# A change to a kernel

A Trainium2 kernel in raw Bass. Each change is traced through the code before it is run; then its result is given, and at the end why.

## The inputs

From the reference program:

~~~python
D_MODEL = 2048
BATCH = 1
SEQ = 256
DEPTH = 1
MEM_LEN = 256
ROPE_THETA = 500000.0
EPS = 1e-6
Q_BLOCK = 128
NEG = -1e30
NSA_HEADS = 16
NSA_KV_HEADS = 4
NSA_HPG = NSA_HEADS // NSA_KV_HEADS
NSA_DK = 96
NSA_DV = 64
NSA_ROT = NSA_DK // 4
CMP_BLOCK = 32
CMP_STRIDE = 16
SEL_BLOCK = 64
SEL_TOPK = 16
WINDOW = 512
MLA_HEADS = 16
MLA_NOPE = 64
MLA_ROPE = 32
MLA_DV = 64
MLA_Q_RANK = 512
MLA_KV_RANK = 256
XA_HEADS = 4
XA_DIM = 128
D_FF = 4 * D_MODEL
SPLITS = (NSA_HEADS * NSA_DK,
          NSA_KV_HEADS * NSA_DK, NSA_KV_HEADS * NSA_DV,
          NSA_KV_HEADS * NSA_DK, NSA_KV_HEADS * NSA_DV,
          NSA_KV_HEADS * NSA_DK, NSA_KV_HEADS * NSA_DV,
          NSA_HEADS * 3,
          MLA_Q_RANK, MLA_KV_RANK, MLA_ROPE,
          D_MODEL, D_MODEL)
D_IN = (NSA_HEADS * NSA_DK + 3 * NSA_KV_HEADS * (NSA_DK + NSA_DV) + NSA_HEADS * 3
        + MLA_Q_RANK + MLA_KV_RANK + MLA_ROPE + 2 * D_MODEL)
PLE_DIM = 256
HEAD_DIM = 128
ATTN_HEADS = 8
def setup_inputs(seed=0):
    out = dict(first_inputs(seed))
    for name, value in second_inputs(seed + 1).items():
        if name != "x":
            out[name + "_2"] = value
    return out
def setup_inputs(seed=0):
    import zlib
    import numpy as np
    out = dict(_drawn_inputs(seed))
    spreads = {}
    factors = {'g_mix': 7.244,
     'cmp_pos_k': 8.0,
     'cmp_pos_v': 8.0,
     'mla_g_q': 8.0,
     'mla_g_kv': 8.0,
     'g_xattn': 8.0,
     'g_mem': 8.0,
     'g_mlp': 2.667,
     'q_norm_2': 8.0,
     'k_norm_2': 8.0,
     'g_ret_2': 3.051,
     'g_ple_2': 22.522,
     'b_ple_gate_2': 200.0}
    for name, (base, spread) in spreads.items():
        noise = np.random.default_rng([zlib.crc32(name.encode()), seed]).standard_normal(out[name].shape)
        drawn = base * np.exp(spread * noise) if base else spread * noise
        out[name] = __import__('jax').numpy.asarray(drawn.astype(out[name].dtype))
    for name, factor in factors.items():
        out[name] = (out[name] * factor).astype(out[name].dtype)
    return out
~~~

## The kernel

This version passes the check below. Parts that the changes do not touch are left out, as marked.

~~~python
from contextlib import ExitStack
import numpy as np
import concourse.bass as bass
from concourse import mybir
F32 = mybir.dt.float32
F32R = mybir.dt.float32r
BF16 = mybir.dt.bfloat16
ALU = mybir.AluOpType
ACT = mybir.ActivationFunctionType
AX = mybir.AxisListType
ds = bass.ds
P = 128
SEQ = 256
TT = SEQ // P
D = 2048
KT = D // P
COLS = 512
GKT = 4
GSIZE = GKT * COLS
RAW = 4
SPLIT = 2
# ... lines 22 to 37 left out
QKV = O_KR + ROPE
O_GA, O_GB = QKV, QKV + D
# ... lines 40 to 51 left out
CONST = {}
# ... lines 53 to 88 left out
    for name, (at, n) in CONST.items():
# ... lines 90 to 101 left out
    for name, (at, n) in CONST2.items():
        two[:, at:at + n] = np.asarray(parts[name], f32).reshape(P, n)
    return one, two
class Walk:
# ... lines 106 to 108 left out
    def val(self, name, off=0, div=1, mul=1):
        v = (self.n[name] + off) // div * mul
        if self.i is None:
            return v
        assert self.step[name] % div == 0
        return self.i * (self.step[name] // div * mul) + v
# ... lines 115 to 131 left out
def plan_items():
    items = []
    def add(kind, **what):
# ... lines 135 to 145 left out
    for what, kind, g, slot in preps(0):
        last = add("prep", what=what, fam=kind, g=g, slot=slot)
# ... lines 148 to 164 left out
        last = add("prep", what=what, fam="xa", g=0, slot=0)
# ... lines 166 to 169 left out
    for what, kind, g, slot in preps(0):
        last = add("prep", what=what, fam=kind, g=g, slot=slot)
# ... lines 172 to 186 left out
def build(nc, a, out):
# ... lines 188 to 190 left out
    with ctx:
        base = -(-nc.sbuf_base // 64) * 64
        KB = 1024
# ... lines 194 to 196 left out
        raw = sb("raw", [P, RAW, GSIZE], F32, 0)
        whi = sb("whi", [P, SPLIT, GSIZE], F32R, 32 * KB)
        wlo = sb("wlo", [P, SPLIT, GSIZE], F32R, 48 * KB)
        A_AT, B_AT, H_AT, W_AT = 64 * KB, 96 * KB, 128 * KB, 144 * KB
        ahi = sb("ahi", [P, KT, SEQ], F32R, A_AT)
        alo = sb("alo", [P, KT, SEQ], F32R, A_AT + 16 * KB)
        bhi = sb("bhi", [P, KT, SEQ], F32R, B_AT)
        blo = sb("blo", [P, KT, SEQ], F32R, B_AT + 16 * KB)
        h = sb("h", [P, TT, D], F32, H_AT)
        qkv = sb("qkv", [P, TT, QKV], F32, W_AT)
# ... lines 207 to 210 left out
        C_AT = P_AT + 24 * KB
# ... lines 212 to 255 left out
        bple = sb("bple", [P, D], F32, W_AT + 48 * KB)
        pr = sb("pr", [P, TT, D], F32, W_AT + 16 * KB)
        gt = [sb(f"gt{n}", [P, TT, COLS], F32, W_AT + 32 * KB + 4 * KB * n) for n in range(2)]
        gu = [sb(f"gu{n}", [P, TT, COLS], F32, W_AT + 40 * KB + 4 * KB * n) for n in range(2)]
        small = [0]
        def sc(name, shape, dtype=F32, parts=P):
            n = int(np.prod(shape)) * (2 if dtype == BF16 else 4)
            at = C_AT + small[0]
# ... lines 264 to 274 left out
        rstd = sc("rstd", [11, TT])
# ... lines 276 to 293 left out
        def const(name):
            at, n = CONST[name]
            return con[:, at:at + n]
        def const2(name):
            at, n = CONST2[name]
            return con2[:, at:at + n]
        ident = const("ident")
        acc = [ctx.enter_context(nc.psum_tensor(f"acc{s}", [P, 2 * COLS], F32)) for s in range(2)]
        tb = [ctx.enter_context(nc.psum_tensor(f"tb{s}", [P, 2 * COLS], F32)) for s in range(2)]
# ... lines 303 to 308 stand in the diff
            "gfin_in", "con2_in", "ple_in", "out_done", "setup"))
        raw_in = [sem(f"raw_in{s}") for s in range(RAW)]
        w_hi, w_lo, mm_done = sem("w_hi"), sem("w_lo"), sem("mm_done")
        acc_free = [sem(f"acc_free{s}") for s in range(2)]
        turn_ready, turn_hi, turned = sem("turn_ready"), sem("turn_hi"), sem("turned")
        small_ready = sem("small_ready")
        ssq_done, var_ready, rstd_ready = sem("ssq_done"), sem("var_ready"), sem("rstd_ready")
        h_ready = sem("h_ready")
        hid_ready = sem("hid_ready")
        a_link, v_link = sem("a_link"), sem("v_link")
        cmp_t, cmp_pos, cmp_h, cmp_in, cmp_th, cmp_g, cmp_o, cmp_end = map(sem, (
            "cmp_t", "cmp_pos", "cmp_h", "cmp_in", "cmp_th", "cmp_g", "cmp_o", "cmp_end"))
        mla_ready, gsig_ready = sem("mla_ready"), sem("gsig_ready")
        front, prep_done, exp_done = sem("front"), sem("prep_done"), sem("exp_done")
        cmp_mask, cmp_sub, cmp_exp = sem("cmp_mask"), sem("cmp_sub"), sem("cmp_exp")
        cmp_p, cmp_pt, cmp_pts, cmp_pv, cmp_done = map(sem, (
            "cmp_p", "cmp_pt", "cmp_pts", "cmp_pv", "cmp_done"))
        max_done, pt_done, pv_done, o_done = map(sem, ("max_done", "pt_done", "pv_done", "o_done"))
        pts_done, ptv_done = sem("pts_done"), sem("ptv_done")
        qk_var, qk_rstd, qk_ready, r_var, r_rstd, r_ready = map(sem, (
            "qk_var", "qk_rstd", "qk_ready", "r_var", "r_rstd", "r_ready"))
        gate_sig, out_ready, z_rstd = sem("gate_sig"), sem("out_ready"), sem("z_rstd")
        def ktiles(w):
            return w.rearrange("(kt p) n -> p kt n", p=P)
        win, win2 = ktiles(a["w_in"]), ktiles(a["w_in_2"])
        tok = lambda ap: ap.rearrange("(t p) n -> p t n", p=P)
# ... lines 335 to 354 left out
        R_X, R_CQ, R_CKV, R_XA, R_MEM, R_MLP, R_FIN, R_MIX2, R_FFN2, R_PLE = range(10)
        R_Z = 10
        NSSQ = {R_X: 4, R_CQ: 1, R_CKV: 1, R_MEM: 4}
        def elements(g):
            return GKT * (QKV - 8 * COLS) if 4 * 8 <= g < 4 * 9 else GSIZE
        def gain(name):
# ... lines 361 to 366 stand in the diff
        def _(sp):
            w = Walk()
            def load(view, src):
                n = w.n["group"]
                if n >= RAW:
                    sp.wait_ge(w_lo, w.val("group", 1 - RAW))
                sp.dma_start(view(raw[:, n % RAW, :]), src).then_inc(raw_in[n % RAW], 16)
                w.n["group"] += 1
            def group(src, c, kt0, gk=GKT, cols=COLS):
                load(lambda r: r[:, 0:gk * cols].rearrange("p (k n) -> p k n", k=gk),
                     src[:, kt0:kt0 + gk, c:c + cols] if isinstance(c, int) else src[:, kt0:kt0 + gk, ds(c, cols)])
            def chunks(src, c, kt0, kts=KT, cols=COLS):
                for k in range(0, kts, GKT):
                    group(src, c, kt0 + k, min(GKT, kts), cols)
# ... lines 381 to 394 stand in the diff
            for c in range(3):
                group(ktiles(a["mla_w_uq"]), c * COLS, 0)
            for name in ("mla_w_uk", "mla_w_uv"):
                group(ktiles(a[name]), 0, 0, 2, 2 * COLS)
            wna, wml = ktiles(a["w_o_nsa"]), ktiles(a["w_o_mla"])
            def gates(i):
                at, at_a, at_b = i * COLS - COLS, i * COLS + (O_GA - COLS), i * COLS + (O_GB - COLS)
                chunks(win, at_a, 0)
                chunks(wna, at, 0, 8)
                chunks(win, at_b, 0)
                chunks(wml, at, 0, 8)
            w.loop(sp, 4, gates, first=1, group=12)
            w.loop(sp, 2, first=1, body=lambda i: [chunks(ktiles(a["w_out"]), i * 2 * COLS + (j - 2) * COLS, 0) for j in range(2)],
# ... lines 408 to 423 left out
            w.loop(sp, 2, first=1, body=lambda i: [chunks(ktiles(a["w_o_2"]), i * 2 * COLS + (j - 2) * COLS, 0) for j in range(2)],
                   group=8)
            wg, wu, wd = ktiles(a["w_gate_2"]), ktiles(a["w_up_2"]), a["w_down_2"]
            def gud(b, pairs=4):
                for c in range(pairs):
                    chunks(wg, b * 4 * COLS + (c - 4) * COLS, 0)
                    chunks(wu, b * 4 * COLS + (c - 4) * COLS, 0)
                for c in range(4):
                    for k in range(0, 4 * pairs, GKT):
                        rows = wd[ds(b * KT * P + (k - KT) * P, GKT * P), col(c)]
                        load(lambda r: r.rearrange("p (k n) -> p k n", k=GKT),
                             rows.rearrange("(k p) n -> p k n", p=P))
            w.loop(sp, 2, gud, first=1, group=48)
            gud(3, 3)
            for c in range(2):
# ... lines 439 to 451 stand in the diff
                pool.dma_start(grows2[0:4, :], a["mla_g_q"].rearrange("(k p) -> k p", p=P)).then_inc(gains_in, 16)
                pool.dma_start(grows2[4:6, :], a["mla_g_kv"].rearrange("(k p) -> k p", p=P)).then_inc(gains_in, 16)
# ... lines 454 to 459 stand in the diff
                pool.dma_start(w2v[:, :], a["cmp_w2_v"]).then_inc(cmpw_in, 16)
                pool.wait_ge(pv_done, items[calls[0][-1]]["u"] + 1)
                pool.dma_start(h[:, :, :], tok(a["x"])).then_inc(h_in, 16)
                pool.wait_ge(turned, 14)
                pool.dma_start(memt[:, :, :], tok(a["mem"])).then_inc(mem_in, 16)
                pool.wait_ge(pv_done, items[calls[1][-1]]["u"] + 1)
                pool.dma_start(gfin[:, :], a["g_final"].rearrange("(a n) -> a n", a=1).to_broadcast([P, D])
                               ).then_inc(gfin_in, 16)
                pool.wait_ge(mm_done, 249)
                pool.dma_start(con2[:, :], a["const2"]).then_inc(con2_in, 16)
                for n, g in enumerate(("q_norm_2", "k_norm_2")):
                    pool.dma_start(qkg[:, n, :], a[g].rearrange("(a n) -> a n", a=1).to_broadcast([P, D2])
                                   ).then_inc(con2_in, 16)
                pool.wait_ge(turned, N_TURN_O2)
                pool.dma_start(bple[:, :], a["b_ple_gate_2"].rearrange("(a n) -> a n", a=1).to_broadcast([P, D])
                               ).then_inc(ple_in, 16)
                pool.dma_start(pin[:, :, :], tok(a["p_2"])).then_inc(ple_in, 16)
        @block.tensor
        def _(pe):
            w = Walk()
            def turn(srcs, wait=None):
                if wait:
                    wait()
                if w.n["turn"] >= 2:
                    pe.wait_ge(turned, w.val("turn", -1))
                for n, src in enumerate(srcs):
                    last = nc.tensor.transpose(tb[w.n["turn"] % 2][:, n * P:(n + 1) * P], src, ident)
                last.then_inc(turn_ready, 1)
# ... lines 488 to 490 left out
            def products(c, n0, cols, hi, lo, kts, slot, goff, gcols, first, last):
                for k, kt in enumerate(kts):
                    for t in range(TT):
                        o = acc[c % 2][:, t * COLS:t * COLS + cols]
                        tt = slice(t * P, (t + 1) * P)
                        wc = slice(k * gcols + goff, k * gcols + goff + cols)
                        st, sp_ = first and k == 0, last and k == len(kts) - 1
                        nc.tensor.matmul(o, hi[:, kt, tt], whi[:, slot, wc], start=st, stop=False)
                        nc.tensor.matmul(o, hi[:, kt, tt], wlo[:, slot, wc], start=False, stop=False)
                        mm = nc.tensor.matmul(o, lo[:, kt, tt], whi[:, slot, wc], start=False, stop=sp_)
                return mm
            def fresh():
                c = w.n["chunk"]
                if c >= 2:
                    pe.wait_ge(acc_free[c % 2], w.val("chunk", 0, div=2))
            def chunk(hi, lo, kts=KT, kt0=0, cols=COLS, hook=None, need=()):
                groups = max(1, kts // GKT)
                gk = kts // groups
                fresh()
                hooks = hook if isinstance(hook, dict) else {groups // 2: hook} if hook else {}
                for j in range(groups):
                    if j in hooks:
                        hooks[j]()
                    if j in need:
                        pe.wait_ge(turned, w.val("turn", -need[j] if isinstance(need, dict) else 0))
                    pe.wait_ge(w_lo, w.val("group", 1))
                    products(w.n["chunk"], 0, cols, hi, lo, [kt0 + j * gk + k for k in range(gk)],
                             w.n["group"] % SPLIT, 0, cols, j == 0, j == groups - 1).then_inc(mm_done, 1)
                    w.n["group"] += 1
                w.n["chunk"] += 1
            AHEAD = {0: 2, 1: 1, 2: 1, 3: 0}
            def two_chunks(hi, lo, kt0, need=True):
                if need:
                    pe.wait_ge(turned, w.val("turn"))
                pe.wait_ge(w_lo, w.val("group", 1))
                for half in range(2):
                    fresh()
                    mm = products(w.n["chunk"], 0, COLS, hi, lo, [kt0, kt0 + 1], w.n["group"] % SPLIT,
                                  half * COLS, 2 * COLS, True, True)
                    w.n["chunk"] += 1
                mm.then_inc(mm_done, 1)
                w.n["group"] += 1
            def x_turn(n):
                turn(pieces(h, n * COLS), lambda: pe.wait_ge(x_in[n], 16))
            pe.wait_ge(const_in, 16)
            pe.wait_ge(gmix_in, 16)
            nc.tensor.transpose(tb[1][:, 0:KT], grows[0:KT, :], ident[0:KT, 0:KT]).then_inc(setup, 1)
# ... lines 538 to 553 stand in the diff
            nc.tensor.transpose(tb[1][:, 128:142], grows2[0:14, :], ident[0:14, 0:14])
# ... lines 555 to 561 stand in the diff
                pe.wait_ge(small_ready, 5)
                for s, (o, d) in enumerate(((O_KC, DK), (O_VC, DV))):
                    for g in range(KVH):
                        for t in range(TT):
                            n = (g * TT + t) * P
                            last = nc.tensor.transpose(tb[s][0:d, n:n + P],
                                                       qkv[:, t, o + g * d:o + (g + 1) * d], ident)
# ... lines 569 to 635 left out
            def attend(call, ready):
                ms = list(calls[call])
                pe.wait_ge(turned, w.val("turn"))
                c = w.n["chunk"]
                def front_of(m):
# ... lines 641 to 664 left out
                    else:
# ... lines 666 to 669 left out
                        for n in range(2):
# ... lines 671 to 683 left out
                            else:
                                for t in range(TT):
                                    at, nk = t * P, (t + 1) * P
# ... lines 687 to 711 left out
                def end_of(m):
# ... lines 713 to 716 left out
                    at = u % 2 * COLS
# ... lines 718 to 787 left out
            def turn_hid(n):
                def wait():
                    pe.wait_ge(hid_ready, w.val("hid", 1))
# ... lines 791 to 815 left out
            def turn_up(n):
                c = w.n["chunk"] - 1
                turn(pieces(hid1[n % 2], 0),
                     lambda: pe.wait_ge(acc_free[c % 2], w.val("chunk", -1, 2) + 1))
            def gud(pairs=4, first=False, last=False):
                for n in range(pairs):
                    if n == 0 and first:
                        chunk(bhi, blo, hook=lambda: turn_chunk(h, 3, C_O2 + 3), need=AHEAD)
                    else:
                        chunk(bhi, blo, hook=(lambda n=n: turn_up(n - 1)) if n else None)
                    chunk(bhi, blo)
                kts = 4 * pairs
                chunk(ahi, alo, kts, hook=lambda: turn_up(pairs - 1), need=(0, pairs - 1))
                for n in range(1, 4):
# ... lines 830 to 832 left out
                    chunk(ahi, alo, kts,
                          hook=(lambda n=n: turn_chunk(h, n - 1, C_PLE - 4 + n - 1)) if last else None)
            gud(first=True)
            gud()
            gud(3, last=True)
# ... lines 838 to 845 stand in the diff
        @block.scalar
        def _(act):
            w = Walk()
            def conv(n):
                for _ in range(n):
                    g = w.n["group"]
                    if w.i is None and g >= total:
                        return
                    act.wait_ge(raw_in[g % RAW], w.val("group", 0, RAW, 16) + 16)
                    if g >= SPLIT:
                        act.wait_ge(mm_done, w.val("group", 1 - SPLIT))
                    n_ = elements(g) if w.i is None else GSIZE
                    nc.scalar.activation(whi[:, g % SPLIT, 0:n_], raw[:, g % RAW, 0:n_], ACT.Copy).then_inc(w_hi, 1)
                    w.n["group"] += 1
            def block_of(n, hook=None, ev=None, early=False):
                def out():
                    act.wait_ge(mm_done, w.val("used", n))
                    ev()
                hooks = hook if isinstance(hook, dict) else {n // 2: hook} if hook else {}
                for j in range(n + 1):
                    if j in hooks:
                        hooks[j]()
                    if early and j == n - 1:
                        out()
                    if j < n:
                        conv(1)
                if ev and not early:
                    out()
                w.n["used"] += n
                w.n["chunk"] += 1
            def take(dst, func=ACT.Copy, r=None, cols=COLS, src=lambda s: s, by=None):
                if r == R_Z:
                    act.wait_ge(z_rstd, 1)
                elif r is not None:
                    act.wait_ge(rstd_ready, NORMS.index(r) + 1)
                c = w.n["chunk"]
                for t in range(TT):
                    scale = 1.0 if r is None else rstd[:, r, t:t + 1]
                    last = nc.scalar.activation(dst(t), src(acc[c % 2][:, t * COLS:t * COLS + cols]), func, scale=scale)
                last.then_inc(by or acc_free[c % 2], 1)
            def turn(hi, kt0, n=GKT, g=None):
                act.wait_ge(turn_ready, w.val("turn", 1))
# ... lines 888 to 891 left out
                else:
                    for k in range(n):
                        last = nc.scalar.activation(hi[:, kt0 + k, :], src[:, k * SEQ:(k + 1) * SEQ], ACT.Copy,
                                                    scale=g[:, k:k + 1])
                last.then_inc(turn_hi, 1)
                w.n["turn"] += 1
            def square(src, r, t, n):
                if w.n["link"]:
                    act.wait_ge(ssq_done, w.n["link"])
                nc.scalar.activation(junk[:, 0:src.shape[-1]], src, ACT.Square,
                                     accum_out=ssq[:, r, t, n:n + 1]).then_inc(ssq_done, 1)
                w.n["link"] += 1
            def root(r):
                act.wait_ge(var_ready, NORMS.index(r) + 1)
                nc.scalar.activation(rstd[:, r, :], var[:, r, :], ACT.Sqrt).then_inc(rstd_ready, 1)
            def squares(src, r, n):
                for t in range(TT):
                    square(src[:, t, col(n)], r, t, n)
            def h_turn(n, r, g, c, hi):
                turn(hi, 4 * n, g=gain(g)[:, 4 * n:4 * n + 4])
                taken_by(act, c + n)
# ... lines 913 to 931 stand in the diff
            w.loop(act, 2, to_qkv, group=8, chunk=2, used=8)
            def gelu(s):
                d = (DK, DV)[s]
                act.wait_ge(cmp_h, s + 1)
                nc.scalar.activation(hid[0:d, s, 3, 0:NB4], tb[s][0:d, 0:NB4], ACT.Gelu_apprx_tanh).then_inc(cmp_g, 1)
            def latent_squares(o, n, r, c):
                taken_by(act, c - 1)
                taken_by(act, c)
                for t in range(TT):
                    square(qkv[:, t, o:o + n], r, t, 0)
            act.wait_ge(small_ready, 5)
            block_of(4, ev=lambda: take(lambda t: qkv[:, t, col(6)], r=R_X))
            block_of(4, {3: lambda: (gelu(0), gelu(1))}, lambda: take(lambda t: qkv[:, t, col(7)], r=R_X))
            last = QKV - 8 * COLS
            block_of(4, {2: lambda: latent_squares(O_CQ, QR, R_CQ, 7), 3: lambda: turn(chi, 0, 4, gT2[:, 0:4])},
                     ev=lambda: take(lambda t: qkv[:, t, 8 * COLS:QKV], r=R_X, cols=last))
            root(R_CQ)
            block_of(1, ev=lambda: take(lambda t: qm[:, t, col(0)], r=R_CQ))
            block_of(1, lambda: (turn(chi, 4, 2, gT2[:, 4:6]), latent_squares(O_CKV, KVR, R_CKV, 8), root(R_CKV)),
                     ev=lambda: take(lambda t: qm[:, t, col(1)], r=R_CQ))
# ... lines 952 to 956 left out
            def two(dst, r=None, src=lambda s: s):
                act.wait_ge(mm_done, w.val("used", 1))
# ... lines 959 to 966 left out
            def attend(call, between={}):
                for m in [*calls[call], calls[call][-1] + 1]:
                    if m in between:
                        between[m]()
                    if m - 1 in calls[call] and items[m - 1]["kind"] == "attn":
# ... lines 972 to 974 left out
                        nc.scalar.activation(pt[:, p % 2, 0, :], tb[0][:, 0:len(BLOCKS[f]) * P],
                                             ACT.Copy).then_inc(pts_done, 1)
# ... lines 977 to 981 left out
                    if it["kind"] == "prep":
# ... lines 983 to 985 left out
                        scale = d ** -0.5 if it["what"] == "q" and f != "ret" else 1.0
                        act.wait_ge(front, m + 1)
                        nc.scalar.activation((q_ if it["what"] == "q" else k_)[0:d, it["slot"], 0:n],
                                             s[0:d, 0:n], ACT.Copy, scale=scale).then_inc(prep_done, 1)
# ... lines 990 to 992 left out
                    elif it["kind"] == "attn":
# ... lines 994 to 996 left out
                        for n in range(2):
                            for t in range(TT):
                                bs = [b for b, (tq, _) in enumerate(BLOCKS[f]) if tq == t]
                                at, end = bs[0] * P, (bs[-1] + 1) * P
# ... lines 1001 to 1025 left out
            block_of(4, lambda: (xa_turn(2), xa_turn(3), root(R_XA)),
                     ev=lambda: take(lambda t: kvx[:, t, col(0)], r=R_MEM))
# ... lines 1028 to 1060 left out
            act.wait_ge(mm_done, w.val("used"))
# ... lines 1062 to 1084 left out
            def gud(pairs=4, first=False, last=False):
                for n in range(pairs):
                    hook = (lambda: turn(ahi, 4 * (n - 1))) if n else None
                    if n == 0 and first:
                        hook = lambda: (o2_turn(3), root(R_FFN2))
                    block_of(4, hook,
                             lambda: take(lambda t: sg[:, t, :], ACT.Sigmoid, R_FFN2, by=gate_sig))
# ... lines 1092 to 1096 left out
                    block_of(pairs, (lambda: ple_turn(n - 1)) if last else None)
            gud(first=True)
            gud()
            gud(3, last=True)
            two(lambda t, half: pr[:, t, col(half)])
# ... lines 1102 to 1107 stand in the diff
        def _(dve):
            w = Walk()
            V = nc.vector
            def link(ins):
                ins.then_inc(v_link, 1)
                w.n["link"] += 1
            def linked():
                dve.wait_ge(v_link, w.val("link"))
            def conv(n):
                for _ in range(n):
                    g = w.n["group"]
                    if w.i is None and g >= total:
                        return
                    dve.wait_ge(w_hi, w.val("group", 1))
                    n_ = elements(g) if w.i is None else GSIZE
                    V.tensor_tensor(wlo[:, g % SPLIT, 0:n_], raw[:, g % RAW, 0:n_],
                                    whi[:, g % SPLIT, 0:n_].bitcast(F32), ALU.subtract).then_inc(w_lo, 1)
                    w.n["group"] += 1
            def block_of(n, hook=None, ev=None, early=False):
                def out():
                    dve.wait_ge(mm_done, w.val("used", n))
                    c = w.n["chunk"]
                    ev(acc[c % 2], acc_free[c % 2])
                hooks = hook if isinstance(hook, dict) else {n // 2: hook} if hook else {}
                for j in range(n + 1):
                    if j in hooks:
                        hooks[j]()
                    if early and j == n - 1:
                        out()
                    if j < n:
                        conv(1)
                if ev and not early:
                    out()
                w.n["used"] += n
                w.n["chunk"] += 1
            def turn(hi, lo, kt0, n=GKT, g=None):
                dve.wait_ge(turn_hi, w.val("turn", 1))
# ... lines 1145 to 1153 left out
                last.then_inc(turned, 1)
                w.n["turn"] += 1
            def variance(r, size):
                dve.wait_ge(ssq_done, squares_before_end(r))
                n = NSSQ.get(r, 4)
                if n > 1:
                    link(V.tensor_reduce(var[:, r, :], ssq[:, r, :, 0:n], AX.X, ALU.add))
                    linked()
                    src = var[:, r, :]
                else:
                    src = ssq[:, r, :, 0]
                link(V.tensor_scalar(var[:, r, :], src, 1.0 / size, EPS, ALU.mult, ALU.add))
                linked()
                V.reciprocal(var[:, r, :], var[:, r, :]).then_inc(var_ready, 1)
            def add_h(n):
                def ev(s, done):
                    V.tensor_tensor(h[:, :, col(n)], v2(s[:, :]), h[:, :, col(n)], ALU.add).then_inc(done, 1)
                return ev
            def rope(x1, x2, c, s, tmp, by=None):
# ... lines 1173 to 1177 left out
                link(V.tensor_tensor(t3, x2, c, ALU.mult))
                linked()
                V.tensor_tensor(x1, t0, t1, ALU.subtract)
                last = V.tensor_tensor(x2, t2, t3, ALU.add)
                if by is None:
                    link(last)
# ... lines 1184 to 1187 left out
                n = int(np.prod(shape))
                names = " ".join("abc"[:len(shape)])
                return [buf[:, i, 0:n].rearrange(f"p ({names}) -> p {names}", **dict(zip("abc", shape)))
                        for i in range(4)]
# ... lines 1192 to 1202 stand in the diff
            linked()
            V.tensor_tensor(gain("g_mix_2"), gain("g_mix_2"), gain("g_final"), ALU.mult).then_inc(small_ready, 1)
            V.tensor_copy(gT2[:, :], tb[1][:, 128:142]).then_inc(small_ready, 1)
            V.tensor_copy(posT[:, 0, :], tb[1][0:DK, 144:144 + CB]).then_inc(small_ready, 1)
# ... lines 1207 to 1213 stand in the diff
            def key_rope(o, by=None):
                k = qkv[:, :, o:o + KVH * DK].rearrange("p t (h d) -> p t h d", d=DK)
                c_, s_ = (cs[n].unsqueeze(2).to_broadcast([P, TT, KVH, half]) for n in ("cosa", "sina"))
                rope(k[:, :, :, 0:half], k[:, :, :, half:ROTA], c_, s_, scratch(rtmp, TT, KVH, half), by=by)
            def query_rope():
                q = qkv[:, :, 0:HEADS * DK].rearrange("p t (h d) -> p t h d", d=DK)
# ... lines 1220 to 1222 left out
            def with_pos(s):
                x1, x2, d = ((k1T, k2T, DK), (v1T, v2T, DV))[s]
                nblk = SEQ // CS
                dve.wait_ge(cmp_t, s + 1)
                src = tb[s][0:d, :].rearrange("p (c j) -> p c j", j=CS)
                for n, x in enumerate((x1, x2)):
                    pos_ = posT[0:d, s:s + 1, n * CS:(n + 1) * CS].to_broadcast([d, KVH * nblk, CS])
                    V.tensor_tensor(x[:, :, :].rearrange("p g (c j) -> p (g c) j", j=CS), src, pos_,
                                    ALU.add).then_inc(cmp_pos, 1)
# ... lines 1232 to 1260 left out
            def mla_operands(t):
# ... lines 1262 to 1269 left out
                dve.wait_ge(mm_done, 37)
# ... lines 1271 to 1283 left out
            def front_of(m):
# ... lines 1285 to 1296 left out
                elif it["kind"] == "cmp":
# ... lines 1298 to 1304 left out
                    V.tensor_tensor(pc_s[:, :, :, :], sc_, b4("cadd"), ALU.add).then_inc(cmp_mask, 1)
# ... lines 1306 to 1311 left out
                    V.tensor_tensor(pc[:, :, :, 0:NC], pc_s[:, :, :, :], b4("cmul"), ALU.mult).then_inc(cmp_p, 1)
            def middle_of(m):
                it = items[m]
                f, p, u = it.get("fam"), it["p"], it["u"]
                if it["kind"] == "attn":
                    pt = {"xa": probTx, "nsa": probT, "mla": probT}.get(f, probT2)
                    dve.wait_ge(pt_done, it["n"] + 1)
                    V.tensor_copy(pt[:, p % 2, 1, :], tb[0][:, COLS:COLS + len(BLOCKS[f]) * P]).then_inc(ptv_done, 1)
# ... lines 1320 to 1330 left out
            def end_of(m):
                it = items[m]
                if it["kind"] == "cmp":
# ... lines 1334 to 1347 left out
                    at = it["u"] % 2 * COLS
                    linked()
                    g = it["g"]
                    for t in range(TT):
# ... lines 1352 to 1355 left out
                        ins = V.tensor_tensor(o, src, k, ALU.mult)
                    ins.then_inc(o_done, 1)
                elif it["kind"] in ("attn", "ret"):
                    f, u = it["fam"], it["u"]
                    dv = VHEAD[f]
                    at = u % 2 * COLS
# ... lines 1362 to 1379 left out
                    if f == "nsa":
                        link(V.tensor_tensor(o_tmp[:, :, :, :], src, k, ALU.mult))
                        linked()
                        V.tensor_tensor(o_view(it), o_view(it), o_tmp[:, :, :, :], ALU.add).then_inc(o_done, 1)
                    else:
                        V.tensor_tensor(o_view(it), src, k, ALU.mult).then_inc(o_done, 1)
            def head_sums_of(m):
                it = items[m]
                at = 4 * it["g"] + 2 * it["pair"]
# ... lines 1389 to 1410 left out
            at = next(m for m in calls[0] if items[m]["kind"] == "cmp" and items[m]["g"] == 2)
            attend(0, {at + 2 * t: lambda t=t: mla_operands(t) for t in range(TT + 1)})
            def gates(i, first=False, last=False):
# ... lines 1414 to 1417 left out
                block_of(2, mixed_turn(0), ev=lambda s, done: (
                    dve.wait_ge(acc_free[(w.n["chunk"] - 1) % 2], w.val("chunk", -1, 2) + 1),
                    V.tensor_tensor(out_(), v2(s[:, :]), sga[:, :, :], ALU.mult).then_inc(done, 1)))
                block_of(4, mixed_turn(1))
                def second(s, done):
                    c = w.n["chunk"]
                    dve.wait_ge(acc_free[(c - 1) % 2], w.val("chunk", -1, 2) + 1)
                    dve.wait_ge(acc_free[c % 2], w.val("chunk", -2, 2) + 1)
                    link(V.tensor_tensor(sgb[:, :, :], v2(s[:, :]), sgb[:, :, :], ALU.mult))
                    linked()
                    V.tensor_tensor(out_(), out_(), sgb[:, :, :], ALU.add).then_inc(done, 1)
# ... lines 1429 to 1450 left out
            def squared(n):
                c = w.n["chunk"]
                dve.wait_ge(acc_free[c % 2], w.val("chunk", 0, 2) + 1)
# ... lines 1454 to 1535 left out
            def silu(j):
                def ev(s, done):
# ... lines 1538 to 1554 left out
            def r_gate():
                linked()
                rr = z[:, :, 3 * W2:4 * W2]
                V.tensor_tensor(rr, rr, rg[:, :, :], ALU.mult).then_inc(r_ready, 1)
# ... lines 1559 to 1567 left out
            def gud(pairs=4, first=False, last=False):
                for n in range(pairs):
                    def gate(s, done):
                        dve.wait_ge(gate_sig, w.val("gate", 1))
                        for t in range(TT):
                            ins = V.scalar_tensor_tensor(gsl[:, t, :], s[:, t * COLS:(t + 1) * COLS],
# ... lines 1574 to 1576 left out
                    def up(s, done):
                        dve.wait_ge(acc_free[(w.n["chunk"] - 1) % 2], w.val("chunk", -1, 2) + 1)
                        for t in range(TT):
                            ins = V.scalar_tensor_tensor(hid1[n % 2][:, t, :], s[:, t * COLS:(t + 1) * COLS],
# ... lines 1581 to 1588 left out
                for n in range(1, 4):
                    if n == 1 and last:
                        turn(ahi, alo, 12, 2)
# ... lines 1592 to 1596 left out
            for _ in range(2):
                conv(1)
                w.n["used"] += 1
                w.n["chunk"] += 2
            dve.wait_ge(ple_in, 32)
            def finish(n):
                dve.wait_ge(gate_sig, 2 + 11 + n + 1)
# ... lines 1604 to 1610 stand in the diff
                        for c in range(C_PLE, C_PLE + 4):
                            taken_by(dve, c)
                    for t in range(TT):
                        last = V.scalar_tensor_tensor(gt[n % 2][:, t, :], s[:, t * COLS:(t + 1) * COLS],
# ... lines 1615 to 1621 stand in the diff
       "q_norm_2", "k_norm_2", "g_ret_2", "w_o_2", "g_ffn_2", "w_gate_2", "w_up_2", "w_down_2", "g_ple_2",
       "w_ple_gate_2", "b_ple_gate_2", "w_ple_proj_2")
def layout(inputs):
    arrays = {}
# ... lines 1626 to 1642 left out
~~~

## The check

Each version is built for the chip and then run in the instruction-level simulator with its race detector on. The run must end, and the outputs must be finite and agree with the reference within bounds. A version can fail by a data race, a semaphore race, a deadlock, NaN or inf, wrong values, a read of memory that it has not written, or a refusal by the build. The simulator fills memory that was never written with NaN and refuses most reads of bytes that still belong to an earlier tile.

## Change 1, to the kernel above

~~~diff
--- before.py
+++ after.py
@@ -303,6 +303,10 @@
         def sem(name):
             return ctx.enter_context(nc.semaphore(name))
         x_in = [sem(f"x_in{n}") for n in range(4)]
+        first_in = [sem(f"first_in{k}") for k in range(GKT - 1)]
+        first_whi, first_wlo, first_ahi, first_lo = map(sem, ("first_whi", "first_wlo", "first_ahi", "first_lo"))
+        half_done, half_logit, half_sig, half_ready = map(sem, (
+            "half_done", "half_logit", "half_sig", "half_ready"))
         const_in, gmix_in, gains_in, cmpw_in, h_in, mem_in = map(sem, (
             "const_in", "gmix_in", "gains_in", "cmpw_in", "h_in", "mem_in"))
         gfin_in, con2_in, ple_in, out_done, setup = map(sem, (
@@ -361,6 +365,8 @@
             return gT[:, GAIN_AT[name]:GAIN_AT[name] + KT]
         def col(n):
             return slice(n * COLS, (n + 1) * COLS)
+        LAST = ((0, col(3)), (1, slice(3 * COLS, 3 * COLS + COLS // 2)),
+                (1, slice(3 * COLS + COLS // 2, 4 * COLS)))
         def v2(ap):
             return ap.rearrange("p (t n) -> p t n", t=2)
         @block.sync
@@ -381,14 +387,19 @@
             def x_cols(n):
                 sp.dma_start(h[:, :, col(n)], tok(a["x"])[:, :, col(n)]).then_inc(x_in[n], 16)
             x_cols(0)
-            group(win, 0, 0)
+            for k in range(GKT):
+                sp.dma_start(raw[:, 0, col(k)], win[:, k, col(0)]).then_inc(
+                    first_in[k] if k < GKT - 1 else raw_in[0], 16)
+            w.n["group"] = 1
+            group(win, COLS, 0)
             x_cols(1)
+            for c in range(2):
+                group(win, c * COLS, GKT)
             x_cols(2)
-            group(win, 0, GKT)
             x_cols(3)
             for k in (2, 3):
-                group(win, 0, k * GKT)
-            chunks(win, COLS, 0)
+                for c in range(2):
+                    group(win, c * COLS, k * GKT)
             w.loop(sp, 3, lambda i: [chunks(win, i * 2 * COLS + (j - 2) * COLS, 0) for j in range(2)],
                    group=8, first=2)
             chunks(win, 8 * COLS, 0, cols=QKV - 8 * COLS)
@@ -439,13 +450,17 @@
                 group(ktiles(a["w_ple_proj_2"]), c * 2 * COLS, 0, 2, 2 * COLS)
             w.loop(sp, 2, first=1, body=lambda i: [chunks(ktiles(a["w_ple_gate_2"]), i * 2 * COLS + (j - 2) * COLS, 0)
                                      for j in range(2)], group=8)
-            for n in range(4):
+            for n in range(3):
                 sp.wait_ge(out_ready, n + 1)
                 sp.dma_start(tok(out[0])[:, :, col(n)], h[:, :, col(n)]).then_inc(out_done, 16)
-            sp.wait_ge(out_done, 16 * 4)
+            for n, (t, c) in enumerate(LAST):
+                sp.wait_ge(half_ready, n + 1)
+                sp.dma_start(tok(out[0])[:, t, c], h[:, t, c]).then_inc(out_done, 16)
+            sp.wait_ge(out_done, 16 * (3 + len(LAST)))
         @block.gpsimd
         def _(pool):
             with nc.allow_non_contiguous_dma(reason="small rows"):
+                pool.wait_ge(mm_done, 2)
                 for n, g in list(enumerate(GAINS))[1:]:
                     pool.dma_start(grows[n * KT:(n + 1) * KT, :],
                                    a[g].rearrange("(k p) -> k p", p=P)).then_inc(gains_in, 16)
@@ -454,6 +469,7 @@
                 pool.dma_start(grows2[6:14, :], a["g_ret_2"].rearrange("(k p) -> k p", p=P)).then_inc(gains_in, 16)
                 pool.dma_start(prow[:, 0:DK], a["cmp_pos_k"]).then_inc(gains_in, 16)
                 pool.dma_start(prow[:, DK:DK + DV], a["cmp_pos_v"]).then_inc(gains_in, 16)
+                pool.wait_ge(mm_done, 12)
                 pool.dma_start(w1k[:, :, :], a["cmp_w1_k"].rearrange("(j d) n -> d j n", d=DK)).then_inc(cmpw_in, 16)
                 pool.dma_start(w1v[:, :, :], a["cmp_w1_v"].rearrange("(j d) n -> d j n", d=DV)).then_inc(cmpw_in, 16)
                 pool.dma_start(w2k[:, :], a["cmp_w2_k"]).then_inc(cmpw_in, 16)
@@ -538,16 +554,24 @@
             x_turn(0)
             pe.wait_ge(small_ready, 1)
             x_turn(1)
-            for j in range(4):
-                if j in (1, 2):
+            for k in range(GKT):
+                if k < GKT - 1:
+                    pe.wait_ge(first_wlo, k + 1)
+                    pe.wait_ge(first_lo, k + 1)
+                else:
+                    pe.wait_ge(w_lo, 1)
+                    pe.wait_ge(turned, 1)
+                last = products(0, 0, COLS, ahi, alo, [k], 0, k * COLS, COLS, k == 0, False)
+            last.then_inc(mm_done, 1)
+            for g in range(1, 8):
+                j, c = divmod(g, 2)
+                if c == 1 and 0 < j < 3:
                     x_turn(j + 1)
-                if j == 0:
-                    fresh()
                 pe.wait_ge(turned, j + 1)
-                pe.wait_ge(w_lo, j + 1)
-                products(0, 0, COLS, ahi, alo, range(4 * j, 4 * j + 4), j % SPLIT, 0, COLS, j == 0, j == 3
+                pe.wait_ge(w_lo, g + 1)
+                products(c, 0, COLS, ahi, alo, range(4 * j, 4 * j + 4), g % SPLIT, 0, COLS, j == 0, j == 3
                          ).then_inc(mm_done, 1)
-            w.n["group"], w.n["chunk"] = 4, 1
+            w.n["group"], w.n["chunk"] = 8, 2
             pe.wait_ge(gains_in, 16 * 12)
             ng = len(GAINS) * KT
             nc.tensor.transpose(tb[1][:, 0:ng], grows[0:ng, :], ident[0:ng, 0:ng])
@@ -555,7 +579,6 @@
             nc.tensor.transpose(tb[1][0:DK, 144:144 + CB], prow[:, 0:DK], ident[0:CB, 0:CB])
             nc.tensor.transpose(tb[1][0:DV, 176:176 + CB], prow[:, DK:DK + DV], ident[0:CB, 0:CB]
                                 ).then_inc(setup, 1)
-            chunk(ahi, alo)
             w.loop(pe, 2, lambda i: [chunk(ahi, alo) for _ in range(2)], group=8, chunk=2)
             def cmp_turn():
                 pe.wait_ge(cmp_in, 1)
@@ -838,8 +861,27 @@
             two_chunks(ahi, alo, 12)
             two_chunks(ahi, alo, 12)
             chunk(bhi, blo, hook=lambda: turn_chunk(h, 3, C_PLE - 1), need=AHEAD)
-            for _ in range(3):
+            for _ in range(2):
                 chunk(bhi, blo)
+            fresh()
+            c = w.n["chunk"]
+            for j in range(4):
+                pe.wait_ge(w_lo, w.val("group", 1))
+                slot = w.n["group"] % SPLIT
+                if j < 3:
+                    products(c, 0, COLS, bhi, blo, range(4 * j, 4 * j + 4), slot, 0, COLS, j == 0, False
+                             ).then_inc(mm_done, 1)
+                else:
+                    for t in range(TT):
+                        o, tt = acc[c % 2][:, t * COLS:(t + 1) * COLS], slice(t * P, (t + 1) * P)
+                        for k in range(GKT):
+                            hi, lo, wc = bhi[:, 4 * j + k, tt], blo[:, 4 * j + k, tt], col(k)
+                            nc.tensor.matmul(o, hi, whi[:, slot, wc], start=False, stop=False)
+                            nc.tensor.matmul(o, hi, wlo[:, slot, wc], start=False, stop=False)
+                            last = nc.tensor.matmul(o, lo, whi[:, slot, wc], start=False, stop=k == GKT - 1)
+                        last.then_inc(half_done, 1)
+                w.n["group"] += 1
+            w.n["chunk"] += 1
         NORMS = (R_X, R_CQ, R_CKV, R_MEM, R_XA, R_MLP, R_FIN, R_MIX2, R_FFN2, R_PLE)
         def squares_before_end(r):
             return sum(TT * NSSQ.get(n, 4) for n in NORMS[:NORMS.index(r) + 1])
@@ -913,19 +955,41 @@
                 squares(h, r, n)
             act.dma_start(con[:, :], a["const"]).then_inc(const_in, 16)
             act.dma_start(grows[0:KT, :], a["g_mix"].rearrange("(k p) -> k p", p=P)).then_inc(gmix_in, 16)
-            conv(1)
-            act.wait_ge(small_ready, 1)
             x_turn = lambda n: turn(ahi, 4 * n, g=gain("g_mix")[:, 4 * n:4 * n + 4])
             def x_squares(n):
                 act.wait_ge(x_in[n], 16)
                 squares(h, R_X, n)
-            x_turn(0)
+            act.wait_ge(small_ready, 1)
+            act.wait_ge(turn_ready, 1)
+            for k in range(GKT):
+                last = nc.scalar.activation(ahi[:, k, :], tb[0][:, k * SEQ:(k + 1) * SEQ], ACT.Copy,
+                                            scale=gain("g_mix")[:, k:k + 1])
+                last.then_inc(first_ahi if k < GKT - 1 else turn_hi, 1)
+                act.wait_ge(first_in[k] if k < GKT - 1 else raw_in[0], 16)
+                nc.scalar.activation(whi[:, 0, col(k)], raw[:, 0, col(k)], ACT.Copy
+                                     ).then_inc(first_whi if k < GKT - 1 else w_hi, 1)
+            w.n["turn"], w.n["group"] = 1, 1
             conv(1)
             x_turn(1)
-            block_of(4, {1: lambda: (x_turn(2), x_squares(0)), 2: lambda: (x_turn(3), x_squares(1)),
-                         3: lambda: (x_squares(2), x_squares(3), root(R_X))},
-                     ev=lambda: take(lambda t: qkv[:, t, col(0)], r=R_X))
-            block_of(4, ev=lambda: take(lambda t: qkv[:, t, col(1)], r=R_X))
+            x_squares(0)
+            conv(1)
+            for n in range(2, 4):
+                conv(1)
+                x_turn(n)
+                x_squares(n - 1)
+                conv(1)
+            x_squares(3)
+            root(R_X)
+            conv(1)
+            act.wait_ge(mm_done, 7)
+            take(lambda t: qkv[:, t, col(0)], r=R_X)
+            conv(1)
+            w.n["chunk"] += 1
+            act.wait_ge(mm_done, 8)
+            take(lambda t: qkv[:, t, col(1)], r=R_X)
+            conv(1)
+            w.n["chunk"] += 1
+            w.n["used"] = 8
             def to_qkv(i):
                 for j in range(2):
                     block_of(4, ev=lambda: take(lambda t: qkv[:, t, ds(i * 2 * COLS + (2 + j) * COLS, COLS)], r=R_X))
@@ -1102,6 +1166,12 @@
             two(lambda t, half: pr[:, t, col(2 + half)])
             for n in range(4):
                 block_of(4, (lambda: (ple_turn(3), root(R_PLE))) if n == 0 else None)
+                if n == 3:
+                    for m, (t, c) in enumerate(LAST):
+                        c = slice(c.start - 3 * COLS, c.stop - 3 * COLS)
+                        act.wait_ge(half_logit, m + 1)
+                        nc.scalar.activation(gu[1][:, t, c], gt[1][:, t, c], ACT.Sigmoid).then_inc(half_sig, 1)
+                    break
                 taken_by(act, C_PG + n)
                 nc.scalar.activation(gu[n % 2][:, :, :], gt[n % 2][:, :, :], ACT.Sigmoid).then_inc(gate_sig, 1)
         @block.vector
@@ -1192,11 +1262,26 @@
             dve.wait_ge(setup, 1)
             V.tensor_copy(gT[:, 0:KT], tb[1][:, 0:KT]).then_inc(small_ready, 1)
             x_turn = lambda n: turn(ahi, alo, 4 * n, g=gain("g_mix")[:, 4 * n:4 * n + 4])
-            conv(1)
-            x_turn(0)
+            for k in range(GKT):
+                end = k == GKT - 1
+                dve.wait_ge(w_hi if end else first_whi, 1 if end else k + 1)
+                V.tensor_tensor(wlo[:, 0, col(k)], raw[:, 0, col(k)], whi[:, 0, col(k)].bitcast(F32),
+                                ALU.subtract).then_inc(w_lo if end else first_wlo, 1)
+                dve.wait_ge(turn_hi if end else first_ahi, 1 if end else k + 1)
+                V.scalar_tensor_tensor(alo[:, k, :], tb[0][:, k * SEQ:(k + 1) * SEQ], gain("g_mix")[:, k:k + 1],
+                                       ahi[:, k, :].bitcast(F32), ALU.mult, ALU.subtract
+                                       ).then_inc(turned if end else first_lo, 1)
+            w.n["turn"], w.n["group"] = 1, 1
             conv(1)
             x_turn(1)
-            block_of(4, {1: lambda: x_turn(2), 2: lambda: x_turn(3), 3: lambda: variance(R_X, D)})
+            conv(2)
+            x_turn(2)
+            conv(2)
+            x_turn(3)
+            conv(1)
+            variance(R_X, D)
+            conv(3)
+            w.n["used"], w.n["chunk"] = 8, 2
             dve.wait_ge(setup, 2)
             ng = len(GAINS) * KT
             link(V.tensor_copy(gT[:, KT:ng], tb[1][:, KT:ng]))
@@ -1207,7 +1292,6 @@
             V.tensor_copy(posT[0:DV, 1, :], tb[1][0:DV, 176:176 + CB]).then_inc(small_ready, 1)
             V.tensor_copy(identb[:, :], ident)
             V.tensor_copy(maskb[:, :], const("mask"))
-            block_of(4)
             w.loop(dve, 2, lambda i: [block_of(4) for _ in range(2)], group=8, chunk=2, used=8)
             half = ROTA // 2
             cs = {n: const(n).rearrange("p (t n) -> p t n", t=TT) for n in ("cosa", "sina", "cosb", "sinb")}
@@ -1604,7 +1688,7 @@
                 link(V.tensor_tensor(gu[n % 2][:, :, :], gu[n % 2][:, :, :], pr[:, :, col(n)], ALU.mult))
                 linked()
                 V.tensor_tensor(h[:, :, col(n)], h[:, :, col(n)], gu[n % 2][:, :, :], ALU.add).then_inc(out_ready, 1)
-            for n in range(4):
+            for n in range(3):
                 def logits(s, done):
                     if n == 0:
                         dve.wait_ge(rstd_ready, len(NORMS))
@@ -1615,7 +1699,27 @@
                                                       rstd[:, R_PLE, t:t + 1], bple[:, col(n)], ALU.mult, ALU.add)
                     last.then_inc(done, 1)
                 block_of(4, (lambda: finish(n - 1)) if n else (lambda: (ple_turn(3), variance(R_PLE, D))), logits)
-            finish(3)
+            block_of(4, lambda: finish(2))
+            s = acc[(w.n["chunk"] - 1) % 2]
+            def half_logits(m):
+                t, c = LAST[m]
+                at = slice(c.start - 3 * COLS, c.stop - 3 * COLS)
+                dve.wait_ge(half_done, t + 1)
+                V.scalar_tensor_tensor(gt[1][:, t, at], s[:, t * COLS + at.start:t * COLS + at.stop],
+                                       rstd[:, R_PLE, t:t + 1], bple[:, c], ALU.mult, ALU.add).then_inc(half_logit, 1)
+            def half_finish(m):
+                t, c = LAST[m]
+                at = slice(c.start - 3 * COLS, c.stop - 3 * COLS)
+                dve.wait_ge(half_sig, m + 1)
+                link(V.tensor_tensor(gu[1][:, t, at], gu[1][:, t, at], pr[:, t, c], ALU.mult))
+                linked()
+                V.tensor_tensor(h[:, t, c], h[:, t, c], gu[1][:, t, at], ALU.add).then_inc(half_ready, 1)
+            half_logits(0)
+            half_finish(0)
+            half_logits(1)
+            half_logits(2)
+            half_finish(1)
+            half_finish(2)
 INS = ("x", "mem", "g_mix", "w_in", "cmp_pos_k", "cmp_w1_k", "cmp_w2_k", "cmp_pos_v", "cmp_w1_v", "cmp_w2_v",
        "mla_g_q", "mla_w_uq", "mla_g_kv", "mla_w_uk", "mla_w_uv", "w_o_nsa", "w_o_mla", "w_out", "g_xattn",
        "g_mem", "xa_wq", "xa_wkv", "xa_wo", "g_mlp", "w_ff1", "w_ff2", "g_final", "p_2", "g_mix_2", "w_in_2",
~~~

### Trace

1. Hunks in order.
 - New semaphores first_in[3], first_whi/wlo/ahi/lo, half_done/logit/sig/ready.
 - LAST: three pieces of the last output block.
 - SP: group 0 becomes four DMAs into raw slot 0; groups 0 to 7 interleave columns 0 and 1.
 - SP tail: three whole stores, then three pieces.
 - Pool: waits mm_done 2 and 12 before small loads.
 - PE start: k-wise products for group 0, then groups 1 to 7 alternating acc[0]/acc[1]; the separate chunk 1 is removed.
 - PE tail: the last chunk is split by t in its last group.
 - ACT and DVE: matching starts and tails.

2. SP order and group numbering. Group 0 is (c0,k0) and group 1 is (c1,k0). `for c in range(2): group(win, c * COLS, GKT)` gives groups 2 and 3, and k=2,3 give 4 to 7. PE uses `j, c = divmod(g, 2)`: g=1 is j0,c1; g=2 is j1,c0; g=7 is j3,c1. These agree. Group 4 waits w_lo >= 1 (group+1-RAW = 1), which is group 0's last subtract. Do the first three subtracts finish before that increment? All four run on DVE in order, and PE and ACT do not read raw after it. ACT's reads of raw slot 0 precede w_hi. The DVE queue is strict FIFO, and first_wlo is also waited by PE. Slot 0's next DMA depends on w_lo=1 alone, so earlier subtracts must have completed; the k=3 subtract waits w_hi, which comes after ACT's Copy. DVE executes in order and the DRAIN empties the pipe before the next op starts, so the earlier reads are over.

3. raw_in[0]: k=3 increments by 16, so group 0 counts 16 once. Group 4's conv waits 4//4*16+16=32. The first_in semaphores take one DMA each, so no partial-count mixing arises. x_in waits are unchanged.

4. PE start. x_turn(0) takes tb[0], turn 0, and x_turn(1) takes tb[1]; the latter comes after small_ready 1, when setup's tb[1] has been read. For k<3 PE waits first_wlo and first_lo k+1. first_lo comes after first_ahi, and first_wlo after first_whi, so both ahi and whi are covered. For k=3 it waits w_lo 1 and turned 1. `products(0,...,[k],0,k*COLS,COLS,k==0,False)` uses enumerate index 0, goff=k*COLS, gcols=COLS, so wc is k*COLS; st is `first and k == 0`, with inner k always 0, so start appears only for the outer k==0. mm_done becomes 1.

5. Groups 1 to 7. Does start on acc[1] disturb acc[0]? acc tiles are [P,1024] fp32, two banks each, and t picks a bank; start clears only its own bank. g=1: j=0, c=1, waits turned 1, w_lo 2. g=2: j=1, turned 2. g=3: c=1, j=1, x_turn(2) waits turned >= turn-1. At w.n["turn"]=2 that is val("turn",-1)=1; tb[0] is then free. g=5: x_turn(3) waits turned 2. g=4 waits turned 3, where DVE's third turn was issued by PE at g=3. g=6 waits turned 4, issued at g=5. No shortage of turns.

6. ACT order: ahi0, whi0, ..., then conv(1) g1, x_turn(1), x_squares(0), conv g2, then n=2: conv g3, x_turn(2), x_squares(1), conv g4; n=3: conv g5, x_turn(3), squares(2), conv g6; squares(3), root, conv g7. g2 conv waits mm_done 1, g3 waits 2, g4 waits 3, g5 waits 4. Could ACT x_turn(2) block? PE issues x_turn(2) before the products of g=3, after g=2, which needs whi g2: already converted. g=3 products need w_lo 4: g3 converted before x_turn(2). g4 conv waits mm_done 3, i.e. g=2, fine. x_turn(3) is issued at PE g=5, after g=4, which needs turned 3 and w_lo 5; both precede on ACT. root(R_X) waits var_ready 1.

7. DVE order: group 0 interleaved, conv g1, x_turn(1), conv g2,g3, x_turn(2), conv g4,g5, x_turn(3), conv g6, variance, conv g7... then `conv(3)` takes g7, g8, g9. ACT: conv g7 comes after root(R_X), which needs variance after g6: no cycle. x_turn(2) on DVE needs turn_hi 3, after ACT g3. DVE g9 requires ACT g9. ACT after root: conv g7, waits mm_done 7 (g=6), take, conv g8, mm_done 8, take, conv g9. ACT g8 needs mm_done 7; g9 needs 8. PE g7 needs w_lo 8. This closes without a cycle.

8. Group counter after the start. ACT: g0, g1, g2, two loops of two (g3 to g6), g7, g8, g9: group becomes 10. DVE: 1+1+2+2+1+3=10. The loop `to_qkv` uses group=8 and relative counts with both engines ahead by two. Was that so before? Old ACT: conv(1), conv(1), block_of(4), block_of(4) = 10, used 8. The lead is the same, and w.n["used"]=8. DVE used and chunk are set to 8 and 2. Old DVE had 10, 8, 2 after its last block_of(4). Agreed.

9. Old DVE performed setup-2 copies between its block_of(4) calls; now conv g8, g9 precede them. ACT's conv g8, g9 need PE's mm_done 7 and 8 only, and PE reaches setup 2 after g7 and gains_in. No DVE copy gates these. PE's tb[1] transposes after g7: tb[1] was last turn 3, and g6 waited turned 4, so both readers are done: turned follows turn_hi. DVE's posT reads follow setup 2. The next user of tb[1], cmp_turn, waits small_ready 5.

10. Acc reuse. take for chunk 0 increments acc_free[0] and chunk 1 acc_free[1]; PE's chunk=2 fresh waits acc_free[0] >= val("chunk",0,div=2)=1. Correct. Chunk 0's mm_done 7 is g=6, the last acc[0] product; ACT reads acc[0] while PE writes acc[1], different banks.

11. Pool waits mm_done 2 before gains, 12 before cmp weights. Does PE need gains_in 192 for progress past mm_done 8? It does; gains need only 2. mm_done 12 is the first chunk of the loop, which needs nothing from cmpw. A semaphore race question: a PE loop increments mm_done monotonically, and the existing wait of 249 shows absolute counting. gains_in at pe: 16*12 is unchanged. grows[0:KT] is loaded separately.

12. ssq chain: ACT squares order 0..3 for R_X is unchanged at 8 increments. x_squares(n-1) waits x_in. junk writes are serialized by ssq_done. h is only read by squares and PE.

13. Tail, PE. The last chunk: three groups increment mm_done; the fourth increments half_done per t. Does anything wait on the missing mm_done? ACT's conv returns at total; DVE's logits no longer runs for n=3. DVE `block_of(4, lambda: finish(2))` has ev=None, so no mm_done wait. ACT's block_of(4, None) has none. Within t=0, start=False accumulates onto earlier groups. acc[c%2][:, 0:512] is bank 0 while PE writes bank 1: DVE half_logits(0) after half_done 1 reads the t=0 bank only. half_logits(1), (2) wait half_done 2. `bhi[:, 4*j+k, tt]` and col(k) match products.

14. Tail, DVE and ACT. `s = acc[(chunk-1)%2]`: after block_of chunk has advanced past the last, so this is the last chunk, matching PE's c. gt[1] reuse: n=1 gt[1] was read by ACT's sigmoid; finish(1) waited gate_sig for it before. gu[1]: ACT writes gu[1] for n=3 after half_logit, and DVE's finish(1) multiply-and-add on gu[1] precedes the half_logit instruction in DVE order. Is that add's completion ordered for ACT? half_logit's increment follows it on the strict FIFO engine, and linked() in finish(2) sits between. bple[:, c] for LAST[0] is col(3), 1536:2048; pieces 1 and 2 have at 0:256 and 256:512, t=1, s at 512:768 and 768:1024. Right.

15. half_finish: link increments v_link, linked waits on it; ACT waits half_logit 1,2,3 in order. DVE waits half_sig 1 before half_logits(1): ACT needs only half_logit 1. No cycle. half_sig and half_logit have one incrementing engine each. SP waits half_ready 1,2,3 and out_done 16*6; out_ready reaches 3 by finish(0..2). finish(2) waits gate_sig 2+11+3=16, whose ACT sigmoid n=2 precedes the n=3 block. ACT `taken_by(act, C_PG+2)` needs logits 2 done. ACT's block n=3 convs come after; DVE's block at j=2 runs finish(2) after converting the two groups that those convs supply, and they do not wait for finish(2).

16. Does the n == 0 path of `logits` with C_PLE waits stay? Loop range(3) retains n==0. Lead at the end: conv returns at total for both engines, unchanged.

17. Weighing: the riskiest new access is the piecewise start: PE reading whi/wlo/ahi/alo quarters while later quarters are written. `first_wlo`, `first_lo` k+1 and the final w_lo/turned close it. The split last bank is closed by half_done per t. Operands are ordinary fp32/F32R slices. The forecast is a pass; a missed ordering in omitted lines is the residual risk.

Verdict before the run: it passes the check (chance of passing: 82 in 100).

### Result

The version failed with a data race.

~~~text
PsumBankConflict: PSUM bank conflict (core 0): DVE READ(tb0) and the earlier Activation READ(tb0) both use PSUM bank 4, partitions 0-31, and nothing orders them: the earlier instruction is Activation instruction #5 and engine DVE is only synchronized with Activation instructions through #4.
Prior Instruction I-13267 : ACT Activation out=[dt.float32r@ahi_52_set+256:[[4096, 128], [1, 256]]] in=[dt.float32@tb0_set+256:[[1024, 128], [1, 256]], 0, dt.float32@gT_114_set+1:[[128, 128], [1, 1]], 0] func=ActivationFunctionType.Copy  update:S[first_ahi]++1
Current Instruction I-15720 : DVE TensorScalarPtr wait:S[first_ahi]>=1 out=[dt.float32r@alo_53_set:[[4096, 128], [1, 256]]] in=[dt.float32@tb0_set:[[1024, 128], [1, 256]], dt.float32@gT_114_set:[[128, 128], [1, 1]], dt.float32@ahi_52_set:[[4096, 128], [1, 256]]] op0=AluOpType.mult reverse0=False op1=AluOpType.subtract reverse1=False apply_transpose=False is_tensor_scalar_addr=False is_scalar_tensor_tensor=True is_tensor_tensor_scan=False negate_second_output=False  update:S[first_lo]++1
~~~

## Trying a fix

The message sets DVE's `scalar_tensor_tensor` for k=0, reading `tb0_set` from column 0 after `first_ahi` >= 1, against Activation instruction #5, the Copy reading `tb0_set+256` for k=1. Each piece is SEQ = 256 fp32, 1 KiB per partition. A PSUM bank holds 2 KiB, so k=0 and k=1 share bank 4, and k=2 and k=3 share the next. DVE has seen only the first `whi` Copy, #4, through `first_whi`. The new wait `1 if end else k + 1` orders bytes, not banks; k=2 against ACT's k=3 has the same slip. A repair must hold DVE until ACT has left the bank: `first_ahi` >= 2 for k=0 and 1, `turn_hi` >= 1 for k=2 and 3. The DVE wait suffices, because ACT's reads wait for nothing from these pieces. In the tail each `half_done` piece already has its own bank.

~~~diff
--- before.py
+++ after.py
@@ -1268,5 +1268,5 @@
                 V.tensor_tensor(wlo[:, 0, col(k)], raw[:, 0, col(k)], whi[:, 0, col(k)].bitcast(F32),
                                 ALU.subtract).then_inc(w_lo if end else first_wlo, 1)
-                dve.wait_ge(turn_hi if end else first_ahi, 1 if end else k + 1)
+                dve.wait_ge(turn_hi if k >= 2 else first_ahi, 1 if k >= 2 else 2)
                 V.scalar_tensor_tensor(alo[:, k, :], tb[0][:, k * SEQ:(k + 1) * SEQ], gain("g_mix")[:, k:k + 1],
                                        ahi[:, k, :].bitcast(F32), ALU.mult, ALU.subtract
~~~

Both ACT reads of a bank now precede both DVE reads of it. ACT reaches its k=1 and k=3 Copies after constants, `turn_ready` and input DMAs only, so no cycle with DVE arises. The third `first_ahi` increment stays uncounted but follows the counted ones on ACT. PE's waits still cover each `ahi` and `alo` piece. The residual risk is a second fault, in the rebuilt start or in the tail, that this early stop hid. Chance of passing: 85 in 100.

The patched version passed the check.

The pass bears out `first_ahi` >= 2 for k=0, the pair that the message named. The need for `turn_hi` >= 1 at k=2 follows from the code; no run reported that pair by itself. It says nothing direct about a chip, where the patched version was not run. The patch cures the fault and gives up two overlaps, DVE's k=0 read with ACT's k=1 copy and k=2 with k=3. "A repair must hold DVE until ACT has left the bank" is false: ACT could instead wait on `first_lo`.

## Why change 1 failed

The Trainium skill's PSUM page gives the rule: a ScalarE read and a VectorE read of one bank and quadrant at once raise `PSUM_COLLISION`, even at disjoint columns, and colliding readers mostly get wrong data. On a chip the harm comes whenever the two reads overlap; whether these timings do was not run.

Before the change, DVE's `turn` opened with `dve.wait_ge(turn_hi, w.val("turn", 1))`, and ACT posted `turn_hi` only after its last copy, so ACT had left the whole tile.

The trace in hindsight. Step 7 passed the site with "group 0 interleaved" and checked only for cycles. Step 4 checked that `first_ahi` and `first_lo` cover PE's operands, and left unchecked whether ACT and DVE could read `tb[0]` in step. Steps 10 and 13 applied the bank rule, but only to PE writing against a reader.

The printed code showed it: ACT's loop reads `tb[0][:, k * SEQ:(k + 1) * SEQ]` for the next k with no wait on `first_lo`, and SEQ = 256 against COLS = 512 puts two values of k in each bank.

Step 17 then named PE's quarter reads as the riskiest access. The waits that it lists cover PE's operands and leave the shared bank open, so its forecast of a pass was wrong, and it looked for the residual risk in omitted lines while the fault stood in printed ones. Step 2 also leaned too far on the DRAIN: the Trainium skill's VectorE page says a next operation that is not held starts earlier, and that the DRAIN is no data-visibility fence.

To carry over. When a change replaces one completion semaphore with per-slice ones, map each slice to its 2 KiB PSUM bank and check that no two of PE, ACT and DVE touch one bank and quadrant unordered, two reads included.
